# A change to a kernel

A Trainium2 kernel in raw Bass. Each change is traced through the code before it is run; then its result is given, and at the end why.

## The inputs

From the reference program:

~~~python
D_MODEL = 1024
BATCH = 1
SEQ = 256
DEPTH = 2
HEAD_DIM = 64
EPS = 1e-6
DA_HEADS = 4
DA_QK = HEAD_DIM
DA_V = 2 * HEAD_DIM
DA_WIDTH = DA_HEADS * DA_V
Q_BLOCK = 128
ROPE_THETA = 500000.0
ROT_DIM = HEAD_DIM // 4
SC_WIDTH = 256
SC_GROUPS = 4
CONV_W = 3
GLA_HEADS = 4
GLA_DK = 32
GLA_DV = 64
GLA_KW = GLA_HEADS * GLA_DK
GLA_VW = GLA_HEADS * GLA_DV
GLA_GATE_RANK = 16
GLA_GATE_TEMP = 16.0
GLA_CHUNK = 64
MIX_WIDTH = DA_WIDTH + SC_WIDTH + GLA_VW
IN_SIZES = (DA_HEADS * 2 * DA_QK, DA_HEADS * 2 * DA_QK, DA_WIDTH,
            SC_WIDTH, SC_WIDTH, SC_WIDTH,
            GLA_KW, GLA_KW, GLA_VW, GLA_VW, GLA_GATE_RANK)
IN_WIDTH = 3088
PEER_HEADS = 8
PEER_NKEYS = 128
PEER_EXPERTS = PEER_NKEYS * PEER_NKEYS
PEER_HALF = 128
PEER_QDIM = 2 * PEER_HALF
PEER_TOPK = 16
PEER_TOKEN_BLOCK = 128
N_MIXERS = 2
N_ATTN_LAYERS = (DEPTH + 1) // 2
N_RET_LAYERS = DEPTH // 2
NORM_EPS = 1e-6
N_NORMS = 6
D_FF = 2816
DILATED_GROUPS = ((128, 1), (512, 4), (2048, 16))
H_A = 16
def setup_inputs(seed=0):
    out = dict(first_inputs(seed))
    for name, value in second_inputs(seed + 1).items():
        if name != "x":
            out[name + "_2"] = value
    return out
def setup_inputs(seed=0):
    import zlib
    import numpy as np
    out = dict(_drawn_inputs(seed))
    spreads = {}
    factors = {'gla_norm': 3.687, 'norm_ffn': 3.923}
    for name, (base, spread) in spreads.items():
        noise = np.random.default_rng([zlib.crc32(name.encode()), seed]).standard_normal(out[name].shape)
        drawn = base * np.exp(spread * noise) if base else spread * noise
        out[name] = __import__('jax').numpy.asarray(drawn.astype(out[name].dtype))
    for name, factor in factors.items():
        out[name] = (out[name] * factor).astype(out[name].dtype)
    return out
~~~

## The kernel

This version passes the check below. Parts that the changes do not touch are left out, as marked.

~~~python
import concourse.bass as bass
from concourse import mybir
from concourse.alu_op_type import AluOpType as ALU
from contextlib import ExitStack, contextmanager
import math
import numpy as np
f32 = mybir.dt.float32
u32 = mybir.dt.uint32
i32 = mybir.dt.int32
ACT = mybir.ActivationFunctionType
AX = mybir.AxisListType.X
P = 128
SEQ = 256
NT = SEQ // P
D = 1024
KD = D // P
# ... lines 17 to 31 left out
TOPK = 16
RING = 6
EARLY = 4
DIAGS = 8
FF = 2816
FP = 256
NPIECE = FF // FP
# ... lines 39 to 44 left out
NBUCKET = 32
RH = 4
RV = 2048
CH = 512
# ... lines 49 to 61 left out
def constants():
# ... lines 63 to 68 left out
    c[:, C_IOTA:C_IOTA + TOPK] = np.arange(TOPK)
# ... lines 70 to 75 left out
    for jt in range(NT):
        rel = np.arange(SEQ)[None] - (jt * P + np.arange(P)[:, None])
        s = slice(jt * SEQ, (jt + 1) * SEQ)
# ... lines 79 to 84 left out
    ahead = [3 - n for n in range(7)] + 2 * [1 - n for n in range(3)]
    for n in range(NBLOCK):
        dil = DIL[groups[n]]
        rel = RES * (STEPS - 1 - np.arange(2 * STEPS - 1)) + ahead[n]
        half, exact = NBUCKET // 2, NBUCKET // 4
        m = np.abs(rel)
        large = exact + (np.log(np.maximum(m, 1) / exact) / np.log(1024 / exact) * (half - exact)).astype(np.int64)
        large = np.minimum(large, half - 1)
        b = (rel > 0) * half + np.where(m < exact, m, large)
        b = np.where((rel % dil == 0) & (m <= RADIUS * dil), b, NBUCKET)
        oh[b, n * P + np.arange(2 * STEPS - 1)] = 1.0
    return {"tables": c, "ret_tables": r, "bucket_onehot": oh}
class Tally:
    def __init__(self, n=0):
        self.n, self.turns = n, []
    def at(self):
        v = self.n
        for reg, per in self.turns:
            v = reg * per + v
        return v
    def add(self, k=1):
        self.n += k
        return self.at()
    def one(self):
        self.n += 1
        return 1
@contextmanager
def turns(eng, trips, counted):
    with eng.Fori(0, trips) as i:
        before = {t: t.n for t in counted}
        for t, per in counted.items():
            t.turns.append((i, per))
        yield i
        for t, per in counted.items():
            assert t.n - before[t] == per, (t.n - before[t], per)
            t.turns.pop()
            t.n = before[t] + trips * per
# ... lines 122 to 127 stand in the diff
NHALF = 4
IN_ORDER = (4, 0, 1, 5, 2, 3)
SUB_BLOCKS = CHUNK * NT // SUB
DVE_AT = {
    "xupd": 18, "sum": 20, "normed": 22, "tail": 27, "gate": 30, "scan": 33, "diff0": 34, "diff1": 37, "glaq": 40,
    "kdn": 42, "prod0": 42, "rope": 46, "prod1": 48, "lam": 50, "sc0": 63, "states": 64, "sc1": 66, "sm0": 67,
    "intra": 69, "sc2": 72, "inter": 74, "sm1": 75, "sc3": 80, "gstats": 82, "convz": 83, "sm2": 84, "conv": 86,
    "sm3": 89, "stats": 95, "stats2": 96, "o0a": 101, "o1a": 104, "sum2": 104, "normed2": 107, "hT2": 109,
    "final": 20, "pre": 24, "early": 28, "mul0": 50, "mul1": 61, "mul2": 74, "mul3": 87}
ACT_AT = {
    "hT": 26, "gate": 33, "p4b": 34, "exps": 36, "trg": 37, "p0b": 40, "decay0": 40, "decay1": 43, "kdn": 46,
    "p1b": 47, "trq": 56, "p5b": 58, "trk": 59, "lam": 60, "sc0": 66, "wts": 66, "sc1": 69, "av0": 71, "p2b": 73,
    "sc2": 75, "pv0": 76, "av1": 79, "p3b": 81, "sc3": 83, "pv1": 84, "trG": 85, "trc": 87, "av2": 88, "pv2": 89,
    "av3": 93, "pv3": 96, "stats": 96, "trO": 100, "hT2": 111, "q0b": 117, "qt0": 118, "qs0": 122, "q1b": 123,
    "qt1": 128, "q2b": 129, "qs1": 131, "qt2": 134, "q3b": 136, "qs2": 137, "qt3": 138, "qs3": 140,
    "columns": 35, "silu0": 48, "silu1": 59, "turn0": 63, "silu2": 72, "turn1": 76, "silu3": 85, "turn2": 88, "turn3": 96}
PE_AT = {
    "hT": 26, "tail": 28, "p4a": 30, "gate": 32, "p4b": 32, "trg": 36, "p0a": 37, "p0b": 39, "p1a": 42, "kdn": 46,
    "p1b": 46, "c0": 49, "p5a": 53, "trq": 56, "p5b": 57, "trk": 59, "c1": 60, "sc0": 65, "states": 65, "p2a": 66,
    "sc1": 68, "intra": 69, "av0": 71, "p2b": 72, "sc2": 74, "inter": 75, "pv0": 75, "p3a": 76, "av1": 79, "p3b": 80,
    "sc3": 82, "pv1": 83, "trG": 86, "trc": 87, "av2": 88, "pv2": 89, "o0b": 90, "av3": 93, "o1b": 93, "pv3": 96,
    "trO": 100, "o0a": 102, "o1a": 105, "hT2": 111, "q0a": 113, "q0b": 116, "qt0": 118, "q1a": 119, "qs0": 122,
    "q1b": 122, "q2a": 125, "qt1": 127, "q2b": 128, "qs1": 131, "q3a": 131, "qt2": 134, "q3b": 135, "qs2": 137,
    "qt3": 138, "qs3": 140,
    "columns": 33, "gate0a": 40, "gate0b": 45, "gate1a": 51, "gate1b": 56, "turn0": 61, "gate2a": 64, "gate2b": 69, "turn1": 74,
    "gate3a": 77, "gate3b": 82, "turn2": 87, "turn3": 94}
POOL_AT = {
    "sum": 26, "diff0": 41, "diff1": 44, "inter": 80, "stats": 100, "sum2": 111,
    "final": 22, "pre": 26}
BASE = [-PE_AT["qs0"] - 2, -6] + [PICKS * (i - 1) for i in range(2, STAGES + 1)]
FOR_ACT = ["hT0", "hT1", "p4", "gT", "p0", "kdT", "p1", "qT", "p5", "kT", "a0", "p2", "o0", "a1", "p3", "o1", "ogT", "cT",
           "a2", "o2", "a3", "o3", "oT", "xT0", "xT1", "q0", "t0", "s0", "q1", "t1", "q2", "s1", "t2", "q3", "s2", "t3", "s3"]
class Strewn:
    def __init__(self, stage, early, at):
        self.slots = (BASE[i] + at[name] for i in range(STAGES + 1) for name in (stage(i) if i < STAGES else early()))
# ... lines 163 to 166 left out
def program(nc, a, out, scratch, plan):
    ctx = ExitStack()
    with ctx:
        def sb(name, shape, dt=f32):
            return ctx.enter_context(nc.sbuf_tensor(name, shape, dt))
        def sem(name):
            return ctx.enter_context(nc.semaphore(name))
        x = sb("x", [P, NT, D])
        xn = sb("xn", [P, NT, D])
        hT = sb("hT", [P, KD, SEQ])
        grow = sb("grow", [P, 2, D])
# ... lines 178 to 183 left out
        junk = sb("junk", [P, D])
# ... lines 185 to 200 left out
        wd = part(2, 2, D)
# ... lines 202 to 217 left out
        urow = part(RING, D)
        vrow = part(RING, D)
        score = part(PH, 2, NKEY)
        rs2 = part(2, NKEY)
        rv = part(2, TOPK)
        rif = part(2, TOPK)
        cand = part(TOPK, TOPK)
        cand2 = part(TOPK * TOPK)
        csc = part(4, TOPK)
        caf = part(2, TOPK)
        oh = part(2, TOPK, TOPK)
        ef = part(2, TOPK)
        eidf = part(TOPK)
        hdot = part(4, TOPK)
        gel = part(4, TOPK)
        gex = part(4, TOPK)
        wgt = part(4, TOPK)
        rsm = part(4, 4)
        ri = part(2, TOPK).bitcast(u32)
        ci = part(TOPK).bitcast(u32)
        cab = part(2, TOPK).bitcast(u32)
        eid = part(4, TOPK).bitcast(u32)
# ... lines 240 to 258 left out
        extra = part(EARLY - 2, SLOT, at=natural)
        hiddenT = part(EARLY, 2, SEQ)
        gated = part(2, FP)
# ... lines 262 to 277 left out
        v2 = part(NT, NG * D)
# ... lines 279 to 296 left out
        rotating = pos[0]
        rtmp = part(4, RH, SEQ)
        rtk = part(4, RH, SEQ)
        yT = part(2 * KD, SEQ, at=rotating)
        rn = part(2, 4, CH)
        xnflat = xn[:, :, :].rearrange("p t n -> p (t n)")
        cells = sb("cells", [P, 4])
        pb = ctx.enter_context(nc.psum_tensor("pb", [P, 8, CH], f32))
        pflat = pb[:, :, :].rearrange("p b n -> p (b n)")
        filled = [sem("bank_filled_for_act"), sem("bank_filled_for_dve")]
        took = [sem("bank_taken_by_act"), sem("bank_taken_by_dve")]
        w_ready = [sem("weights_ready_0"), sem("weights_ready_1")]
        w_free = [sem("weights_free_0"), sem("weights_free_1")]
        wd_ready = [sem("down_weights_ready_0"), sem("down_weights_ready_1")]
        wd_free = [sem("down_weights_free_0"), sem("down_weights_free_1")]
        h_ready = [sem(f"weight_half_ready_{s}") for s in range(NHALF)]
        h_free = [sem(f"weight_half_free_{s}") for s in range(NHALF)]
        tab_ready, x_ready = sem("tables_ready"), [sem("x_ready_0"), sem("x_ready_1")]
        pos_ready = sem("positions_ready")
        par_ready, par2_ready = sem("first_parameters_ready"), sem("other_parameters_ready")
        grow_ready = [sem("gains_ready_0"), sem("gains_ready_1")]
        onehot_ready, toep_stored, rtab_ready = sem("onehot_ready"), sem("bias_rows_stored"), sem("ret_tables_ready")
        dve_pe, act_pe = sem("dve_wrote_for_pe"), sem("act_wrote_for_pe")
        dve_act, act_dve = sem("dve_wrote_for_act"), sem("act_wrote_for_dve")
        dve_pool, pool_dve = sem("dve_wrote_for_pool"), sem("pool_wrote_for_dve")
        pool_act, act_pool = sem("pool_wrote_for_act"), sem("act_wrote_for_pool")
        pe_dve, pe_act = sem("pe_summed_for_dve"), sem("pe_summed_for_act")
        pool_set = sem("pool_set_constants")
# ... lines 325 to 330 stand in the diff
        extra_ready = [sem(f"extra_weights_ready_{s}") for s in range(EARLY - 2)]
        bias_ready = [sem("bias_ready_0"), sem("bias_ready_1")]
        outs_summed, outs_taken = sem("pair_outputs_summed"), sem("pair_outputs_taken")
        maps_read = sem("attention_scores_read")
        decays_ready = sem("gla_decays_ready")
        outputs_copied = sem("retention_outputs_copied")
        scores_read = sem("scores_read_by_dve")
        x_done, gains_used = sem("x_done"), sem("gains_used")
        stored = sem("output_stored")
        mark = {}
        block = ctx.enter_context(nc.Block())
        def bias_columns():
            return ((0, slice(0, 448)), (0, slice(448, 896)), (1, slice(896, 1280)), (2, slice(1280, NBLOCK * P)))
        def window(h, rh):
            return bass.AP(tensor=scratch.tensor, offset=h * ROWW + rh * P, ap=[[1, STEPS], [P, WINDOW], [1, STEPS]])
        gains = [a[n][i // NT] for i in range(STAGES) for n in ("norm_mix", "norm_ffn")]
        for stage, n in plan:
            g2 = a["norm_gains_2"]
            gains += {
                "final": lambda: [a["norm_final"]],
                "swiglu": lambda: [g2[n // 2, 4 * (n % 2)], g2[n // 2, 4 * (n % 2) + 1]],
                "dilated": lambda: [g2[0, 2], g2[0, 3]], "retention": lambda: [g2[1, 2], g2[1, 3]],
            }[stage]()
        n_norms = len(gains)
        prompt, params = [], []
        for l in range(DEPTH):
            (params if l else prompt).extend([
                (a["w_in"][l].rearrange("(k p) n -> p k n", p=P)[:, :, COL_LR:IN_W], wtail[:, l, :, :]),
# ... lines 359 to 376 left out
        def _(pe):
# ... lines 378 to 536 left out
            def stage(i):
# ... lines 538 to 557 left out
                def contractions(c):
                    pe.wait_ge(dve_pe, from_dve.add(1))
                    for b in range(2):
                        rows = slice(c * CHUNK + b * SUB, c * CHUNK + (b + 1) * SUB)
# ... lines 562 to 565 left out
                    rows = slice(c * CHUNK, c * CHUNK + SUB)
# ... lines 567 to 630 left out
                for c in range(2 - t):
                    r = slice(c * CHUNK, (c + 1) * CHUNK)
                    nc.tensor.matmul(dve_bank()[:, 0:SEQ], kdn[r, :], proj[r, 2048:2048 + SEQ],
                                     start=True, stop=True).then_inc(filled[1], 1)
                def first_maps():
# ... lines 636 to 640 left out
                    for c in range(2):
                        r = slice(c * CHUNK, (c + 1) * CHUNK)
# ... lines 643 to 654 left out
                for c in range(2):
                    r = slice(c * CHUNK, (c + 1) * CHUNK)
# ... lines 657 to 710 left out
                    yield f"qs{c}"
                    o = act_bank(f"s{c}")
                    pe.wait_ge(took[0], acted(i, f"t{c}"))
                    if c == 0 and t == 0:
                        pe.wait_ge(took[1], given[1].at() + 2)
                    for b in range(4):
                        ins = nc.tensor.matmul(o[:, b * P:(b + 1) * P], pq[:, b, :], keyT[:, b % 2, :],
                                               start=True, stop=True)
                        if b == 0:
                            free_half(ins)
                    ins.then_inc(filled[0], 1)
                yield "q0a"
                o = act_bank("q0")
                pe.wait_ge(took[0], acted(i, "xT1"))
                half_chunk(o, 0)
                yield "q0b"
                half_chunk(o, 1).then_inc(filled[0], 1)
                yield from turned(0)
                yield from chunk(1, "q1", lambda: keyed(0))
                for c in (2, 3):
                    yield from chunk(c, f"q{c}", lambda: turned(c - 1))
                    yield from keyed(c - 1)
                yield from turned(3)
                yield from keyed(3)
            def weighted_row(n):
                i = n // PICKS
                t = i % NT
                if n % PICKS == 0:
# ... lines 739 to 748 stand in the diff
                return (w[:, j, :] if j < 2 else extra[:, j - 2, :]).rearrange("p (a k n) -> p a k n", a=2, k=KD)
            def piece_gate(j, cols, ks):
                wk = piece_weights(j)
                for k in ks:
                    ins = nc.tensor.matmul(pb[:, 7 - 2 * (j % 2), :], cols(k), wk[:, :, k, :], start=k == 0, stop=k == KD - 1)
                    if cols is late:
                        release(ins)
                if ks[-1] == KD - 1:
                    ins.then_inc(pe_act, 1)
            def piece_turn(j, n):
                if n >= 2:
                    pe.wait_ge(act_pe, from_act.n + n - 1)
                pe.wait_ge(dve_pe, from_dve.add(1))
                for m in range(2):
                    ins = nc.tensor.transpose(pb[:, 4 + 2 * (j % 2), m * P:(m + 1) * P], gated[:, j % 2, m * P:(m + 1) * P], ident)
                ins.then_inc(pe_act, 1)
            def soon(k):
                return h1[:, k, :]
            def late(k):
                return hT[:, k, P:2 * P]
            def early():
                yield "columns"
                pe.wait_ge(dve_pe, from_dve.add(1))
                for c in range(2):
                    pe.wait_ge(took[0], given[0].add(1))
                    o = ring(0)
                    for b in range(4 * c, 4 * c + 4):
                        ins = nc.tensor.transpose(o[:, b % 4 * P:(b % 4 + 1) * P], xn[:, 0, b * P:(b + 1) * P], ident)
# ... lines 777 to 793 left out
                for j in range(2, EARLY):
# ... lines 795 to 797 left out
                yield f"turn{EARLY - 1}"
                piece_turn(EARLY - 1, EARLY - 1)
            def first_block():
                mixers = Strewn(stage, early, PE_AT)
                mixers.upto(-1)
                for n in range(STAGES * PICKS + LAG_SUM):
# ... lines 804 to 806 left out
            def swiglu():
                def down_of(j, ts, src):
                    s = j % 2
                    for m in range(2):
                        for t in ts:
                            for half in range(2):
                                ins = nc.tensor.matmul(pb[:, 2 * t + half, :], src[:, m, t * P:(t + 1) * P],
                                                       wd[:, s, m, half * CH:(half + 1) * CH],
# ... lines 815 to 817 left out
                def after_early():
# ... lines 819 to 829 left out
                    piece_turn(0, EARLY)
                    piece_gate(2, late, range(KD))
                    piece_turn(1, EARLY + 1)
                    pe.wait_ge(act_pe, from_act.n + EARLY + 1)
                    down_of(0, (1,), hiddenT[:, 0]).then_inc(wd_free[0], 1)
                    piece_gate(3, late, range(KD))
                    piece_turn(2, EARLY + 2)
                    pe.wait_ge(act_pe, from_act.n + EARLY + 2)
                    down_of(1, (1,), hiddenT[:, 1]).then_inc(wd_free[1], 1)
                    pe.wait_ge(act_pe, from_act.n + EARLY + 3)
                    gate_up(EARLY, between=lambda: piece_turn(3, EARLY + 3))
                    pe.wait_ge(act_pe, from_act.add(2 * EARLY))
                    for j in range(2, EARLY):
                        pe.wait_ge(wd_ready[j % 2], filledwd[j % 2].add(16))
                        down_of(j, range(NT), hiddenT[:, j]).then_inc(wd_free[j % 2], 1)
                    for j in range(EARLY + 1, NPIECE - 1):
# ... lines 846 to 884 left out
                def down(j, first=False):
# ... lines 886 to 891 left out
                    for m in range(2):
                        for t in range(NT):
                            for half in range(2):
                                ins = nc.tensor.matmul(pb[:, 2 * t + half, :], ffh[:, s, m, t * P:(t + 1) * P],
                                                       wd[:, s, m, half * CH:(half + 1) * CH],
# ... lines 897 to 899 left out
                def last_downs():
                    pieces = (NPIECE - 2, NPIECE - 1)
                    for t in range(NT):
                        for j in pieces:
# ... lines 904 to 907 left out
                            for m in range(2):
                                for half in range(2):
                                    ins = nc.tensor.matmul(pb[:, 2 * t + half, :], ffh[:, s, m, t * P:(t + 1) * P],
                                                           wd[:, s, m, half * CH:(half + 1) * CH],
# ... lines 912 to 934 left out
            def dilated():
# ... lines 936 to 977 left out
                def scores(u):
                    h, t = divmod(u, NT)
                    r = slice((h % 2) * ADH, (h % 2 + 1) * ADH)
# ... lines 981 to 985 left out
                    for g, cols, keys in ((0, slice(0, SEQ), slice(0, SEQ)), (1, slice(SEQ, SEQ + P), slice(t * P, (t + 1) * P)),
                                          (2, slice(SEQ + P, KEYS), slice(t * P, (t + 1) * P))):
# ... lines 988 to 990 left out
                def weighted(u):
# ... lines 992 to 1000 left out
                    for j, (g, kt) in enumerate(((0, 0), (0, 1), (1, t), (2, t))):
                        ins = nc.tensor.matmul(o, v2[:, kt, g * D + h * ADH:g * D + (h + 1) * ADH],
# ... lines 1003 to 1096 left out
        def _(dve):
# ... lines 1098 to 1112 left out
            def norm(dst=None, signal=True):
# ... lines 1114 to 1121 left out
                V.tensor_scalar(st[:, 2:4], st[:, 0:2], 1.0 / D, EPS, ALU.mult, ALU.add).then_inc(dve_pool, 1)
# ... lines 1123 to 1140 left out
            def post_norm(factor, last=False):
                from_pe.add(2)
                g = gains_row()
                for t in range(NT):
                    for h in range(2):
                        cols = slice(h * CH, (h + 1) * CH)
# ... lines 1147 to 1152 left out
                    V.tensor_scalar(st[:, 2 + t:3 + t], st[:, 12 + t:13 + t], 1.0 / D, EPS, ALU.mult, ALU.add).then_inc(dve_pool, 1)
# ... lines 1154 to 1169 left out
                    V.tensor_scalar(st[:, 6 + t:7 + t], st[:, t:t + 1], 1.0 / D, EPS, ALU.mult, ALU.add).then_inc(dve_pool, 1)
# ... lines 1171 to 1202 left out
            def stage(i):
# ... lines 1204 to 1210 left out
                def square(gain):
# ... lines 1212 to 1214 left out
                    V.tensor_scalar(st[:, 2:3], st[:, 0:1], 1.0 / D, EPS, ALU.mult, ALU.add).then_inc(dve_pool, 1)
# ... lines 1216 to 1220 left out
                yield "sum"
# ... lines 1222 to 1238 left out
                for c in range(2):
                    s = slice(c * CHUNK, (c + 1) * CHUNK)
# ... lines 1241 to 1274 left out
                def decayed(c):
                    dve.wait_ge(decays_ready, 2 * i + c + 1)
                    m = slice(2 * c, 2 * c + 2)
# ... lines 1278 to 1280 left out
                for c in range(2):
                    yield f"diff{c}"
                    m = slice(2 * c, 2 * c + 2)
# ... lines 1284 to 1408 left out
                    V.tensor_tensor(h1[:, 4 + b, :], y, bT[:, b, :], ALU.mult).then_inc(own_dve, own.one())
                    dve.wait_ge(own_dve, own.at())
                V.tensor_scalar(junk[:, 0:P], gainrow[:, L, :], 1.0 - lam_init, None, ALU.mult).then_inc(own_dve, own.one())
                told().then_inc(dve_pe, 1)
                yield "sm3"
                mixed(3)
                yield "stats"
                dve.wait_ge(act_dve, from_act.add(1))
                V.tensor_scalar(st[:, 40:44], st[:, 40:44], 1.0 / P, EPS, ALU.mult, ALU.add).then_inc(dve_pool, 1)
                V.tensor_tensor(oda[:], oda[:], junk[:, 0:P].unsqueeze(1).broadcast_to([P, QH, P]), ALU.mult).then_inc(own_dve, own.one())
                yield "stats2"
                dve.wait_ge(own_dve, own.at())
                dve.wait_ge(pool_dve, from_pool.add(1))
                V.tensor_tensor(oda[:], oda[:], st[:, 40:44].unsqueeze(2).broadcast_to([P, QH, P]), ALU.mult).then_inc(dve_pe, 1)
                for c in range(2):
                    yield f"o{c}a"
                    s = slice(c * CH, (c + 1) * CH)
                    dve.wait_ge(filled[1], got.add(1))
                    V.tensor_tensor(x[:, t, s], bank(), x[:, t, s], ALU.add).then_inc(took[1], 1)
                yield "sum2"
                dve.wait_ge(took[1], got.at() + 2)
                square(1)
                yield "normed2"
                scaled()
                yield "hT2"
                if t == 0:
                    dve.wait_ge(filled[1], got.add(1))
                    V.tensor_copy(keyT[:], bank()[:, 0:2 * P].rearrange("p (a d) -> p a d", a=2)).then_inc(took[1], 1)
# ... lines 1437 to 1442 stand in the diff
                dve.wait_ge(own_dve, own.at())
            iota_k = tab[:, C_IOTA:C_IOTA + TOPK].unsqueeze(1).broadcast_to([P, TOPK, TOPK])
            def route(u):
                i, h = divmod(u, PH)
                j = u % 4
                L = i // NT
                dve.wait_ge(took[0], acted(i, f"s{h // 2}"))
                if u >= 4:
                    dve.wait_ge(v_used, (u - 3) * TOPK)
                for m in range(2):
                    V.max(rv[:, m, 0:8], score[:, h, m, :]).then_inc(own_dve, own.one())
                dve.wait_ge(own_dve, own.at())
                for m in range(2):
                    V.max_index(ri[:, m, 0:8], rv[:, m, 0:8], score[:, h, m, :]).then_inc(own_dve, own.one())
                    V.match_replace(rs2[:, m, :], rv[:, m, 0:8], score[:, h, m, :], -3e38).then_inc(own_dve, own.one())
                yield
                dve.wait_ge(own_dve, own.at())
                for m in range(2):
                    V.max(rv[:, m, 8:16], rs2[:, m, :]).then_inc(own_dve, own.one())
                dve.wait_ge(own_dve, own.at())
                for m in range(2):
                    V.max_index(ri[:, m, 8:16], rv[:, m, 8:16], rs2[:, m, :]).then_inc(own_dve, own.one())
                V.tensor_tensor(cand[:], rv[:, 0, :].unsqueeze(2).broadcast_to([P, TOPK, TOPK]),
                                rv[:, 1, :].unsqueeze(1).broadcast_to([P, TOPK, TOPK]), ALU.add).then_inc(own_dve, own.one())
                dve.wait_ge(own_dve, own.at())
                V.tensor_copy(rif[:], ri[:]).then_inc(own_dve, own.one())
                cf = cand[:, :, :].rearrange("p a b -> p (a b)")
                V.max(csc[:, j, 0:8], cf).then_inc(own_dve, own.one())
# ... lines 1471 to 1475 left out
                V.max(csc[:, j, 8:16], cand2[:]).then_inc(own_dve, own.one())
                dve.wait_ge(own_dve, own.at())
                V.max_index(ci[:, 8:16], csc[:, j, 8:16], cand2[:]).then_inc(own_dve, own.one())
                V.tensor_scalar(rsm[:, j, 0:1], csc[:, j, 0:1], -1.0, None, ALU.mult).then_inc(topk_ready, 1)
                dve.wait_ge(own_dve, own.at())
                V.tensor_single_scalar(cab[:, 0, :], ci[:], 4, ALU.logical_shift_right).then_inc(own_dve, own.one())
                V.tensor_single_scalar(cab[:, 1, :], ci[:], 15, ALU.bitwise_and).then_inc(own_dve, own.one())
                dve.wait_ge(own_dve, own.at())
                V.tensor_copy(caf[:], cab[:]).then_inc(own_dve, own.one())
                dve.wait_ge(own_dve, own.at())
                for m in range(2):
                    V.tensor_tensor(oh[:, m], caf[:, m, :].unsqueeze(2).broadcast_to([P, TOPK, TOPK]),
                                    iota_k, ALU.is_equal).then_inc(own_dve, own.one())
                yield
                dve.wait_ge(own_dve, own.at())
                for m in range(2):
                    V.tensor_tensor(oh[:, m], oh[:, m], rif[:, m, :].unsqueeze(1).broadcast_to([P, TOPK, TOPK]),
                                    ALU.mult).then_inc(own_dve, own.one())
                dve.wait_ge(own_dve, own.at())
                V.reduce_sum(ef[:], oh[:], AX).then_inc(own_dve, own.one())
                dve.wait_ge(own_dve, own.at())
                V.scalar_tensor_tensor(out=eidf[:], in0=ef[:, 0, :], scalar=float(NKEY), in1=ef[:, 1, :],
                                       op0=ALU.mult, op1=ALU.add).then_inc(own_dve, own.one())
                dve.wait_ge(own_dve, own.at())
                V.tensor_scalar(eid[:, j, :], eidf[:], float(L * NKEY * NKEY), None, ALU.add).then_inc(eid_ready, 1)
            def dot(n):
                row = urow[:, n % RING, :]
                dve.wait_ge(u_ready[n % RING], 16 * (n // RING + 1))
# ... lines 1504 to 1509 stand in the diff
            def weight(u):
                dve.wait_ge(own_dve, own.at())
                dve.wait_ge(gel_ready, u + 1)
                V.scalar_tensor_tensor(out=wgt[:, u % 4, :], in0=gel[:, u % 4, :], scalar=rsm[:, u % 4, 2:3],
                                       in1=gex[:, u % 4, :], op0=ALU.mult, op1=ALU.mult).then_inc(wgt_ready, 1)
            rows = []
            def square_of(t):
                V.tensor_tensor_reduce(out=xn[:, t, :], in0=x[:, t, :], in1=x[:, t, :], scale=1.0, scalar=0.0,
                                       op0=ALU.mult, op1=ALU.add, accum_out=st[:, t:t + 1]).then_inc(own_dve, own.one())
                dve.wait_ge(own_dve, own.at())
                V.tensor_scalar(st[:, 2 + t:3 + t], st[:, t:t + 1], 1.0 / D, EPS, ALU.mult, ALU.add).then_inc(dve_pool, 1)
            def final_norm(t):
                dve.wait_ge(pool_dve, from_pool.add(1))
                V.scalar_tensor_tensor(out=x[:, t, :], in0=x[:, t, :], scalar=st[:, 4 + t:5 + t], in1=rows[0],
                                       op0=ALU.mult, op1=ALU.mult).then_inc(own_dve, own.one())
                dve.wait_ge(own_dve, own.at())
            def pre_norm(t):
                dve.wait_ge(pool_dve, from_pool.add(1))
                V.scalar_tensor_tensor(out=xn[:, t, :], in0=x[:, t, :], scalar=st[:, 4 + t:5 + t], in1=rows[1],
                                       op0=ALU.mult, op1=ALU.mult).then_inc(dve_pe, 1)
            def piece_hidden(j):
                dve.wait_ge(act_dve, from_act.add(1))
                V.tensor_tensor(gated[:, j % 2, :], gated[:, j % 2, :], pb[:, 7 - 2 * (j % 2), SEQ:2 * SEQ],
                                ALU.mult).then_inc(dve_pe, 1)
            def early():
                yield "final"
                square_of(0)
                yield "pre"
                rows.append(gains_row())
                final_norm(0)
                square_of(0)
                yield "early"
                rows.append(gains_row())
                pre_norm(0)
                for j in range(EARLY):
                    yield f"mul{j}"
                    piece_hidden(j)
            def first_block():
                rotation_tables()
                mixers = Strewn(stage, early, DVE_AT)
                mixers.upto(-1)
                for _ in route(0):
                    pass
                heads = STAGES * PH
                for n in range(STAGES * PICKS):
                    u, k = divmod(n, TOPK)
                    dot(n)
                    if k == 0 and u:
                        share(u - 1)
                    if k == 1 and u:
                        weight(u - 1)
                    if k == ROUTE_AT and u + 1 < heads:
# ... lines 1562 to 1572 stand in the diff
                    square_of(1)
                    final_norm(1)
                    square_of(1)
                    pre_norm(1)
                    told().then_inc(gains_used, 1)
                else:
                    norm()
                def first_hidden(t):
                    dve.wait_ge(act_dve, from_act.add(1))
                    V.tensor_tensor(ffs[:, 0, t, :], ffs[:, 0, t, :], pb[:, 7 - 2 * t, SEQ:2 * SEQ], ALU.mult).then_inc(dve_pe, 1)
                def hidden(j):
                    for m in range(2):
                        dve.wait_ge(act_dve, from_act.add(1))
                        V.tensor_tensor(ffh[:, j % 2, m, :], ffs[:, j % 2, m, :],
                                        pb[:, 4 + 2 * (j % 2) + m, SEQ:2 * SEQ], ALU.mult).then_inc(dve_pe, 1)
                if rows:
                    rows.clear()
                    for j in range(EARLY):
                        piece_hidden(j)
                    for j in range(EARLY, NPIECE):
                        hidden(j)
                else:
                    for t in range(NT):
                        first_hidden(t)
                    with turns(dve, (NPIECE - 1) // 2, {from_act: 4}):
                        hidden(1)
                        hidden(2)
                post_norm(0.5, last)
# ... lines 1601 to 1786 left out
        def _(act):
# ... lines 1788 to 1805 left out
            rest = [junk[:, 0:CH], junk[:, CH:D], ptmp[:, 0, :], ptmp[:, 1, :]]
# ... lines 1807 to 1835 left out
            def stage(i):
# ... lines 1837 to 1868 left out
                for n in range(2):
                    s = slice(n * CHUNK, (n + 1) * CHUNK)
# ... lines 1871 to 1877 left out
                for c in range(2):
                    yield f"decay{c}"
                    act.wait_ge(pool_act, 2 * i + c + 1)
                    m = slice(2 * c, 2 * c + 2)
# ... lines 1882 to 1888 left out
                for m in range(2):
                    r = slice(m * QK, (m + 1) * QK)
# ... lines 1891 to 1907 left out
                for r in (slice(0, SUB), slice(CHUNK, CHUNK + SUB)):
# ... lines 1909 to 1977 left out
            def gelu(u):
                act.wait_ge(u_used, (u + 1) * TOPK)
                A.activation(gel[:, u % 4, :], hdot[:, u % 4, :], ACT.Gelu).then_inc(gel_ready, 1)
            def diagonal(n):
                u, k = divmod(n, TOPK)
                act.wait_ge(wgt_ready, u + 1)
                if n >= DIAGS:
                    act.wait_ge(v_used, n - DIAGS + 1)
                A.activation(diag[:, n % DIAGS, :], ident, ACT.Copy, scale=wgt[:, u % 4, k:k + 1]).then_inc(diag_ready, 1)
# ... lines 1987 to 1993 left out
            def early():
# ... lines 1995 to 1999 left out
                for j in range(1, EARLY):
# ... lines 2001 to 2004 left out
                yield f"turn{EARLY - 1}"
                piece_turn(EARLY - 1, 0)
            def first_block():
# ... lines 2008 to 2011 left out
                heads = STAGES * PH
                for n in range(STAGES * PICKS):
                    u, k = divmod(n, TOPK)
# ... lines 2015 to 2022 left out
                for n in range(STAGES * PICKS - LAG_DIAG, STAGES * PICKS):
                    diagonal(n)
            def swiglu(last=False):
# ... lines 2026 to 2040 left out
                if not started[0]:
# ... lines 2042 to 2045 left out
                    for j in range(1, EARLY):
                        piece_gates(j)
                        piece_turn(j - 1, 1)
                    gates(EARLY, between=lambda: piece_turn(EARLY - 1, 1))
                    for j in range(EARLY + 1, NPIECE):
# ... lines 2051 to 2158 left out
        def _(pool):
# ... lines 2160 to 2184 left out
            def stage(i):
# ... lines 2186 to 2188 left out
                yield "sum"
                rooted(st[:, 4:5], st[:, 2:3], 1)
                load_gains()
                for c in range(2):
                    yield f"diff{c}"
                    pool.wait_ge(dve_pool, from_dve.add(1))
                    m = slice(2 * c, 2 * c + 2)
                    G.affine_select(out=M[:, m], in_=M[:, m], compare_op=ALU.is_ge, fill=masked, base=0,
                                    pattern=[[0, 2], [1, SUB], [-1, SUB]], channel_multiplier=0).then_inc(pool_act, 1)
                yield "inter"
                rooted(st[:, 48:52], st[:, 48:52], 4)
                yield "stats"
                rooted(st[:, 40:44], st[:, 40:44], 4)
                yield "sum2"
                rooted(st[:, 4:5], st[:, 2:3], 1)
                load_gains()
            def early():
                yield "final"
                pool.wait_ge(dve_pool, from_dve.add(1))
                root(st[:, 4:5], st[:, 2:3], 1)
                load_gains()
                yield "pre"
                pool.wait_ge(dve_pool, from_dve.add(1))
                root(st[:, 4:5], st[:, 2:3], 1)
            table_u = a["peer_u"].rearrange("l e d -> (l e) d")
            table_v = a["peer_v"].rearrange("l e d -> (l e) d")
            def gather_u(n):
                u, k = divmod(n, TOPK)
                if k == 0:
                    pool.wait_ge(eid_ready, u + 1)
                if n >= RING:
                    pool.wait_ge(u_used, n - RING + 1)
                G.indirect_dma_start(
                    out=urow[:, n % RING, :], out_offset=None, in_=table_u,
                    in_offset=bass.IndirectOffsetOnAxis(ap=eid[:, u % 4, k:k + 1], axis=0)
                ).then_inc(u_ready[n % RING], 16)
            def gather_v(n):
# ... lines 2226 to 2231 stand in the diff
                ).then_inc(v_ready[n % RING], 16)
            def first_block():
                mixers = Strewn(stage, early, POOL_AT)
                mixers.upto(-1)
                for n in range(STAGES * PICKS):
                    gather_u(n)
                    if n >= LAG_V:
                        gather_v(n - LAG_V)
                    mixers.upto(n)
                for n in range(STAGES * PICKS - LAG_V, STAGES * PICKS):
                    gather_v(n)
            def dilated():
                pool.wait_ge(took[1], mark["bias"] + 2)
                pool.dma_start(scratch[:, 0:NBLOCK * P], xnflat[0:AH, 0:NBLOCK * P]).then_inc(toep_stored, 16)
                norms_by_tile()
            def retention():
                pool.dma_start(rtab[:], a["ret_tables"]).then_inc(rtab_ready, 16)
                pool.dma_start(dlg[:, 0, :], a["ret_decay_logit_2"].rearrange("o d h -> (o d h)").partition_broadcast(P)
                               ).then_inc(rtab_ready, 16)
                for h in range(RH):
                    pool.wait_ge(act_pool, from_act.add(1))
                    d = dec[:, h, :, :].rearrange("p a s -> p (a s)")
                    G.tensor_tensor(d[:, 0:CH], d[:, 0:CH], rtab[:, R_MF:R_MF + CH], ALU.mult).then_inc(own_pool, own.one())
                    G.tensor_tensor(d[:, CH:2 * CH], d[:, CH:2 * CH], rtab[:, R_MB:R_MB + CH],
                                    ALU.mult).then_inc(pool_dve, 1)
                    pool.wait_ge(own_pool, own.at())
                pool.wait_ge(dve_pool, from_dve.add(1))
                k4 = rk[:, :, :].rearrange("p (h a) s -> p a h s", a=2)
# ... lines 2260 to 2293 left out
        def _(sp):
# ... lines 2295 to 2304 left out
            def chunk(mat, col, row=0):
                v = mat[row:row + D, :].rearrange("(k p) n -> p k n", p=P)
                return [(0, KD * CH, v[:, :, bass.ds(col, CH)] if not isinstance(col, int) else v[:, :, col:col + CH])]
            halves = [0]
            def half(mat, c, part):
# ... lines 2310 to 2313 left out
                src = mat[part * (D // 2):(part + 1) * (D // 2), c * CH:(c + 1) * CH].rearrange("(k p) n -> p k n", p=P)
                sp.dma_start(wh[:, s, :].rearrange("p (k n) -> p k n", n=CH), src).then_inc(h_ready[s], 16)
            def first_block():
                for i in range(STAGES):
# ... lines 2318 to 2321 left out
                    for n, piece in enumerate(pieces):
                        half(*piece)
                        if i == 0 and n == NHALF - 1:
                            with nc.allow_non_contiguous_dma(reason="columns of small parameters"):
                                for src, dst in params:
                                    sp.dma_start(dst, src, allow_slow_non_contiguous=True).then_inc(par2_ready, 16)
                for s in range(NHALF):
                    sp.wait_ge(h_free[s], halves[0] // NHALF)
            def swiglu(l, s):
                wg, wu = (a[n][l, s].rearrange("(k p) n -> p k n", p=P) for n in ("ffn_w_gate_2", "ffn_w_up_2"))
                wdn = a["ffn_w_down_2"][l, s].rearrange("(j m p) n -> p j m n", p=P, m=2)
                def piece(j, s):
                    n = KD * FP
                    c = bass.ds(j * FP, FP)
                    fill([(0, n, wg[:, :, c]), (n, n, wu[:, :, c])])
                    if not isinstance(j, int):
                        sp.wait_ge(wd_free[s], downs[s].add(1))
                    elif posts[0]:
                        sp.wait_ge(pe_dve, mark["sums"][2 * posts[0] - 1])
                    sp.dma_start(wd[:, s, :, :], wdn[:, bass.ds(j, 1), :, :].rearrange("p j m n -> p (j m) n")
                                 ).then_inc(wd_ready[s], 16)
                if (l, s) == (0, 0):
                    n = KD * FP
                    for j in range(2):
                        c = slice(j * FP, (j + 1) * FP)
                        fill([(0, n, wg[:, :, c]), (n, n, wu[:, :, c])])
                    sp.wait_ge(took[0], acted(STAGES - 1, "s3"))
                    for j in range(2, EARLY):
                        for b, src in enumerate((wg, wu)):
# ... lines 2351 to 2358 stand in the diff
                        sp.dma_start(wd[:, j % 2, :, :], wdn[:, j, :, :]).then_inc(wd_ready[j % 2], 16)
                    return
                piece(0, 0)
                with turns(sp, (NPIECE - 1) // 2, {fills[0]: 1, fills[1]: 1, downs[0]: 1, downs[1]: 1}) as i:
                    piece(i * 2 + 1, 1)
                    piece(i * 2 + 2, 0)
            def dilated():
                slot[0] = 0
                win = a["attn_w_in_2"][0].rearrange("(k p) (g m n) -> p g m k n", p=P, g=NG, m=3)
                def refill(s, srcs, dsts):
                    sp.wait_ge(w_free[s], fills[s].add(1))
                    for src, dst in zip(srcs, dsts):
                        sp.dma_start(dst, src).then_inc(w_ready[s], 16)
                wa = w[:, 0, :].rearrange("p (m k n) -> p m k n", m=4, k=KD)
                def biases(pair):
                    if pair >= 2:
                        sp.wait_ge(scores_read, 4 * (pair - 1))
                    for h in (2 * pair, 2 * pair + 1):
                        for rh in range(2):
                            sp.dma_start(bias[rh * STEPS:(rh + 1) * STEPS, h % 4, :].rearrange("p (b c) -> p b c", b=WINDOW),
                                         window(h, rh)).then_inc(bias_ready[pair % 2], 16)
                for pair in range(PAIRS):
                    c = slice(pair * P, (pair + 1) * P)
                    refill(0, [win[:, g, m, :, c] for g in range(2) for m in range(2)], [wa[:, m] for m in range(4)])
                    if pair == 0:
                        sp.wait_ge(pe_dve, mark["sums"][2 * posts[0] - 1])
                    refill(1, [win[:, 2, m, :, c] for m in range(2)] + [win[:, g, 2, :, c] for g in range(NG)],
                           [wqk[:, m] for m in range(2)] + [wv[:, g] for g in range(NG)])
# ... lines 2387 to 2393 left out
            def retention():
                cols = [2 * D, D, D + CH, 0, CH]
                cols += [2 * D + d * RV + h * CH for h in range(RH) for d in range(3)][1:]
                for c in cols:
                    fill(chunk(a["ret_w_in_2"][0], c))
                for r in range(2):
                    for c in range(2):
                        fill(chunk(a["ret_w_out_2"][0], c * CH, r * D))
# ... lines 2402 to 2425 left out
def kernel(**inputs):
# ... lines 2427 to 2434 left out
    out = nc.dram_tensor("out", (1, SEQ, D), f32, kind="ExternalOutput").ap()
# ... lines 2436 to 2438 left out
~~~

## The check

Each version is built for the chip and then run in the instruction-level simulator with its race detector on. The run must end, and the outputs must be finite and agree with the reference within bounds. A version can fail by a data race, a semaphore race, a deadlock, NaN or inf, wrong values, a read of memory that it has not written, or a refusal by the build. The simulator fills memory that was never written with NaN and refuses most reads of bytes that still belong to an earlier tile.

## Change 1, to the kernel above

~~~diff
--- before.py
+++ after.py
@@ -122,6 +122,12 @@
 PLAN = [("final", 0), ("swiglu", 0), ("dilated", 0), ("swiglu", 1), ("swiglu", 2), ("retention", 0), ("swiglu", 3)]
 STAGES = DEPTH * NT
 PICKS = PH * TOPK
+TAIL = STAGES * PICKS - TOPK
+LAG_ADD = 22
+def shared(n):
+    return n >= TAIL or n % TOPK in (2, 4, 6, 8)
+def shared_ahead(n):
+    return sum(shared(m) for m in range(n))
 LAG_V, LAG_DIAG, LAG_SUM = 18, 19, 21
 ROUTE_AT = 6
 HALF = KD // 2 * CH
@@ -325,6 +331,7 @@
         own_dve, own_act, own_pool = sem("own_dve"), sem("own_act"), sem("own_pool")
         u_ready = [sem(f"u_row_ready_{r}") for r in range(RING)]
         v_ready = [sem(f"v_row_ready_{r}") for r in range(RING)]
+        v_added = sem("v_rows_added")
         u_used, v_used, diag_ready = sem("u_rows_used"), sem("v_rows_used"), sem("diagonals_ready")
         topk_ready, eid_ready = sem("best_scores_ready"), sem("expert_numbers_ready")
         exp_ready, gel_ready, wgt_ready = sem("exponentials_ready"), sem("gelu_ready"), sem("pick_weights_ready")
@@ -739,10 +746,10 @@
                     pe.wait_ge(maps_read, (i + 1) * QH)
                 pe.wait_ge(diag_ready, n + 1)
                 pe.wait_ge(v_ready[n % RING], 16 * (n // RING + 1))
-                for half in range(2):
+                for half in range(1 if shared(n) else 2):
                     ins = nc.tensor.matmul(pb[:, 2 * t + half, :], diag[:, n % DIAGS, :],
                                            vrow[:, n % RING, half * CH:(half + 1) * CH],
-                                           start=n % PICKS == 0, stop=(n + 1) % PICKS == 0)
+                                           start=n % PICKS == 0, stop=(n + 1) % PICKS == 0 or half == 1 and n + 1 == TAIL)
                 ins.then_inc(v_used, 1)
             started = [False]
             def piece_weights(j):
@@ -1437,6 +1444,7 @@
             def added(i):
                 t = i % NT
                 dve.wait_ge(v_used, (i + 1) * PICKS)
+                dve.wait_ge(v_added, shared_ahead((i + 1) * PICKS))
                 for h in range(2):
                     s = slice(h * CH, (h + 1) * CH)
                     V.tensor_tensor(x[:, t, s], pb[:, 2 * t + h, :], x[:, t, s], ALU.add).then_inc(own_dve, own.one())
@@ -1504,6 +1512,15 @@
                 V.tensor_tensor_reduce(out=row, in0=row, in1=xn[:, n // PICKS % NT, :], scale=1.0, scalar=0.0,
                                        op0=ALU.mult, op1=ALU.add,
                                        accum_out=hdot[:, n // TOPK % 4, n % TOPK:n % TOPK + 1]).then_inc(u_used, 1)
+            def added_row(n):
+                t, before = n // PICKS % NT, shared_ahead(n)
+                dve.wait_ge(wgt_ready, n // TOPK + 1)
+                dve.wait_ge(v_ready[n % RING], 16 * (n // RING + 1))
+                if before:
+                    dve.wait_ge(v_added, before)
+                V.scalar_tensor_tensor(out=x[:, t, CH:D], in0=vrow[:, n % RING, CH:D],
+                                       scalar=wgt[:, n // TOPK % 4, n % TOPK:n % TOPK + 1], in1=x[:, t, CH:D],
+                                       op0=ALU.mult, op1=ALU.add).then_inc(v_added, 1)
             def share(u):
                 dve.wait_ge(exp_ready, u + 1)
                 V.reciprocal(rsm[:, u % 4, 2:3], rsm[:, u % 4, 1:2]).then_inc(own_dve, own.one())
@@ -1562,11 +1579,15 @@
                         chosen = route(u + 1)
                     if ROUTE_AT < k <= ROUTE_AT + 4 and u + 1 < heads:
                         next(chosen, None)
+                    if n >= LAG_ADD and shared(n - LAG_ADD):
+                        added_row(n - LAG_ADD)
                     mixers.upto(n)
                     if n == PICKS * (STAGES - 1) + DVE_AT["xupd"]:
                         added(STAGES - 2)
                 share(heads - 1)
                 weight(heads - 1)
+                for n in range(TAIL, STAGES * PICKS):
+                    added_row(n)
                 added(STAGES - 1)
             def swiglu(last=False):
                 if rows:
@@ -2226,6 +2247,8 @@
                 u, k = divmod(n, TOPK)
                 if n >= RING:
                     pool.wait_ge(v_used, n - RING + 1)
+                if n >= RING and shared(n - RING):
+                    pool.wait_ge(v_added, shared_ahead(n - RING + 1))
                 G.indirect_dma_start(
                     out=vrow[:, n % RING, :], out_offset=None, in_=table_v,
                     in_offset=bass.IndirectOffsetOnAxis(ap=eid[:, u % 4, k:k + 1], axis=0)
@@ -2351,8 +2374,9 @@
                             sp.dma_start(extra[:, j - 2, b * n:(b + 1) * n].rearrange("p (k n) -> p k n", k=KD),
                                          src[:, :, j * FP:(j + 1) * FP]).then_inc(extra_ready[j - 2], 16)
                     for j in range(NPIECE):
-                        if j >= EARLY:
-                            c = slice(j * FP, (j + 1) * FP)
+                        ahead = {2: (EARLY, EARLY + 1)}.get(j, (j,) if j > EARLY + 1 else ())
+                        for i in ahead:
+                            c = slice(i * FP, (i + 1) * FP)
                             fill([(0, n, wg[:, :, c]), (n, n, wu[:, :, c])])
                         if j:
                             sp.wait_ge(wd_free[j % 2], downs[j % 2].add(1))
~~~

### Trace

1. The diff, hunk by hunk.
 - Constants: `TAIL`, `LAG_ADD = 22`, `shared(n)`, `shared_ahead(n)`.
 - Semaphore: `v_added`.
 - PE `weighted_row`: shared picks write only bank `2*t`; the stop flag of bank `2*t+1` also falls on n + 1 == TAIL.
 - DVE `added(i)`: a further wait on `v_added`.
 - DVE `added_row(n)`: reads `vrow`, `wgt` and x, writes `x[:, t, CH:D]`, increments `v_added`.
 - DVE `first_block`: `added_row(n - LAG_ADD)` before `mixers.upto(n)`; rows from TAIL on after the loop.
 - Pool `gather_v`: a wait on `v_added` before a `vrow` slot is refilled.
 - SP `swiglu(0, 0)`: piece 5 is filled together with piece 4 at j == 2.

2. Constants. `BASE` and the loops use PICKS = PH * TOPK and STAGES = 4. NT = 256/128 = 2. PEER_HEADS = 8 gives PICKS = 128, so 512 picks and TAIL = 496. Shared picks have n % 16 in {2, 4, 6, 8}, plus all of 496..511. `shared_ahead(128)` = 32 and `shared_ahead(512)` = 31*4 + 16 = 140.

3. PSUM flags. Can bank `2*t+1` lose its start or stop? Starts fall at n = 0, 128, 256, 384, with n % 16 == 0, never shared. Stops at 127, 255, 383 have n % 16 == 15 and are unshared. Pick 511 is shared, so half 1 of that stage ends at 495, which is unshared, and `half == 1 and n + 1 == TAIL` sets stop there. Half 0 stops at 511. The loop always runs half 0, so `ins` is defined. Closed.

4. Operands of `added_row`. `vrow`, `wgt` and x are SBUF, with a per-partition scalar `[P, 1]`, all legal on the Vector engine. `wgt` is awaited by `wgt_ready` n//16 + 1, and `vrow` by the slot's full multiple of 16. The slot's next DMA is held back by the new Pool wait, so its count cannot be met early. Can `wgt[:, u % 4]` be overwritten first? `weight(u+4)` comes at DVE slot about 16(u+5)+1, after slot 16u+8+22. Closed.

5. Ordering on x. The Trainium skill's Vector engine page says that the drain does not make a same-engine read-after-write safe. Does each read of x wait for the previous write? `added_row` waits `v_added >= before`, which covers its predecessor. `added` waits for the whole stage's count. For stage 0 the last shared pick is 120, run at slot 142, ahead of `"xupd"` of stage 2 at 128 + 18 = 146. For stage 2 the last is 376, at slot 398, ahead of the explicit slot 402. The final rows 496..511 follow `weight(heads - 1)`. Closed as far as printed.

6. Slot reuse in Pool. `gather_v(n)` is issued in Pool loop trip S = n + 18. It waits for row m = n - 6 = S - 24, and DVE runs `added_row(m)` in its trip m + 22 = S - 2. So if m is shared, Pool trip S cannot pass until DVE has reached trip S - 2. The wait used before, `gather_u`'s (`u_used` in the lines left out of the diff but printed in the kernel), needs only `dot(S - 6)`. The new wait brings the two queues four trips closer. Question: does DVE anywhere wait, in a trip at most S - 3, for something Pool produces at or after trip S?

7. The DVE/Pool handshakes. Pool's order in a trip is `gather_u(n)`, `gather_v(n - LAG_V)`, then `mixers.upto(n)`. DVE's order is `dot(n)`, routing, `added_row(n - LAG_ADD)`, then `mixers.upto(n)`. The tables place Pool's answers later than DVE's waits: DVE `"stats2": 96` against Pool `"stats": 100`, and DVE `"normed2": 107` against Pool `"sum2": 111`. At `"stats2"` the printed line is `dve.wait_ge(pool_dve, from_pool.add(1))`, and Pool's `rooted(st[:, 40:44], st[:, 40:44], 4)` after `yield "stats"` answers it. The bodies of `rooted` and `Strewn.upto` are left out; the slots `BASE[i] + at[name]` are printed and the trip argument is the same n on both engines.

8. First trips, stage 1, `BASE[1] = -6`. DVE `"normed"` is at slot 16 and Pool `"sum"` at 20; at Pool trip 20 m = -4, so the new wait is not issued. DVE `"stats2"` is at 96 - 6 = 90, Pool `"stats"` at 100 - 6 = 94. Pool's trips on the way:
 - trip 91: m = 67, 67 % 16 = 3, no new wait.
 - trip 92: m = 68, residue 4, shared; needs `added_row(68)`, DVE trip 90, before that trip's `mixers.upto(90)`. Passes.
 - trip 93: m = 69, residue 5, no wait.
 - trip 94: `gather_v(76)`, m = 70, residue 6, shared. It waits `v_added >= shared_ahead(71)` = 4*4 + 3 = 19 (66, 68 and 70 in head 4).
 Row 70 is added in DVE trip 92.

9. Values at that point. DVE sits in trip 90 inside `mixers.upto(90)`, at `"stats2"`. Its completed rows are 16 of the first four heads plus 66 (trip 88) and 68 (trip 90), so `v_added` = 18. Pool in trip 94 waits for 19, and its `mixers.upto(94)`, where `"stats"` increments `pool_dve`, stands after that wait on the same queue. DVE cannot reach trip 92 before that increment.

10. Can something break the cycle? Only `added_row` increments `v_added`, and it is on DVE's in-order queue. Could an earlier Pool increment satisfy the `"stats2"` count? `from_pool` on DVE counts consecutive increments, and Pool's `"stats"` is the one paired with `"stats2"`; an earlier one would have to exceed the pairing that the original kernel uses. Could `"stats"` be issued earlier? Its slot of 94 is unaltered by the diff. Without the change, Pool at trip 94 needs `u_used` 89, `dot(88)`, and PE's `v_used`, neither behind DVE trip 90, so the original passes that place.

11. The pattern recurs. Stage 2 has base 128: DVE `"normed2"` at slot 235, Pool `"sum2"` at 239. At Pool trip 238, m = 214, residue 6, shared, needing DVE trip 236. The wait inside `scaled()` is left out, so this one stays secondary to step 9.

12. SP. Piece 5's `fill` moves from j = 5 to j = 2, after piece 4's. Each `fill` keeps its order and alternating slot; between them stood the `wd` waits for j = 2, 3 and 4. PE calls `gate_up(EARLY, ...)` after the downs of pieces 0 and 1, yet the frees of `w` slots 0 and 1 come from pieces 1 and 2's late gates, partly left out. No cycle is visible there; the finding above comes earlier in time in any case.

13. Weighing. Flags, operands and x ordering close. The cycle between DVE at `"stats2"` (trip 90) and Pool's `v_added >= 19` (trip 94) does not depend on timing, because both queues are in order. The forecast is a hang in stage 1 of the first block, before any output can be compared. The remaining uncertainty is the unseen bodies of `rooted` and `Strewn`.

Verdict before the run: it deadlocks (chance of passing: 8 in 100).

### Result

The version deadlocked.

~~~text
DeadlockException: Deadlock detected!
simulate(): machine quiescent with 11 timeline(s) still parked — deadlock:
  Core 0: DVE waits for PL, PL waits for DVE.
  The program has branches, so an instruction said to be still to come may never run.
  Core 0: DVE is stuck at I-7740 (TensorTensor, kernel.py:1429): pool_wrote_for_dve (Sem136) is 6 and must be >= 7. PL I-15169 (TensorTensor, kernel.py:2191) would add 1, but comes 2 instructions after I-15166, where PL is stuck; 44 more instructions would add to it.
  Core 0: PL is stuck at I-15166 (RegisterMove, just before kernel.py:2252): v_rows_added (Sem157) is 18 and must be >= 19. DVE I-7748 (TensorScalarPtr, kernel.py:1521) would add 1, but comes 6 instructions after I-7740, where DVE is stuck; 121 more instructions would add to it.
  Core 0: PE is stuck at I-1123 (EventSemaphore, just before kernel.py:542): dve_wrote_for_pe (Sem131) is 29 and must be >= 30. DVE I-7740 (TensorTensor, kernel.py:1429) would add 1, but DVE is stuck at i
~~~

## Trying a fix

Steps 8 to 10 found this cycle: DVE's `pool_wrote_for_dve` wait, 6 against 7, is `"stats2"`, and PL's `v_rows_added` wait, 18 against 19, is `gather_v(76)` needing row 70. `LAG_ADD = 22` is at fault: Pool leads by four slots, so the lag may be at most 24 - 4 = 20.

~~~diff
--- before.py
+++ after.py
@@ -124,5 +124,5 @@
 PICKS = PH * TOPK
 TAIL = STAGES * PICKS - TOPK
-LAG_ADD = 22
+LAG_ADD = 20
 def shared(n):
     return n >= TAIL or n % TOPK in (2, 4, 6, 8)
~~~

Pool trip S now needs only `added_row` of DVE trip S - 4, placed before that trip's mixer part, which covers `"stats2"` and also `"normed"` and `"normed2"`. Row n still follows `weight` (lag above 17) and `gather_v` (lag 18), and no row from `TAIL` on enters the loop. DVE now waits for Pool trip d - 2 instead of d - 4. Left-out waits, and the earlier fill of piece 5, are the remaining risks. Chance of passing: 77 in 100.

The patched version passed the check.

The pass confirms that `LAG_ADD = 20` cures the cycle; the version was not run on a chip. The whole change stays; added rows get two trips less slack behind their gathers. No other printed place needs mending. What the forecast says of `"normed"` and `"normed2"` rests on left-out `scaled()`. The SP hunk was not tested alone.

## Why change 1 failed

The rule comes from the code's waits and program order: Pool trip S needs row S - 24 if that row is shared, and it is added in DVE trip S - 24 + `LAG_ADD`, while DVE may already wait in trip S - 4 for what Pool's trip S gives. Before the change the wait on `u_used` in `gather_u` needed only `dot(S - 6)` from DVE, two trips before that wait.

A chip would hang too (not run): the Trainium skill's PSUM page calls these engines' queues strict FIFO, and its hang page lists unsatisfiable waits.

The trace in hindsight. The trace's forecast was right, by the right cause. Steps 8 to 10 decided it and hold.

Step 12 is false in "between them stood the `wd` waits for j = 2, 3 and 4". Before the change piece 4 was filled at j = 4 and piece 5 at j = 5, so only the wait for j = 4 stood between them; the waits for 2 and 3 preceded both.

Step 11's second place is sound in its numbers but rests on the left-out `scaled()`. Step 8 leans on left-out `Strewn.upto` and `rooted`; the message bears it out. The patched version keeps the SP hunk and the flags and passes, so neither fails the check in that combination.

To carry over. When a change makes one in-order queue wait for a lagged step of another, compare that step's trip with the earliest trip in which the other queue already waits for the first one's answer.
